# A change to a kernel

A Trainium2 kernel in Tile. Each change is traced through the code before it is run; then its result is given, and at the end why.

## The inputs

From the reference program:

~~~python
D_MODEL = 1024
BATCH = 1
SEQ = 2048
DEPTH = 1
N_MIXERS = 2
EPS = 1e-6
ATT_Q_HEADS = 16
ATT_KV_HEADS = 4
ATT_GROUP = ATT_Q_HEADS // ATT_KV_HEADS
ATT_HEAD_DIM = 64
WINDOW = 128
ATT_BLOCK = 128
REL_BUCKETS = 32
REL_MAX_DIST = 128
RET_HEADS = 4
RET_QK_DIM = D_MODEL // RET_HEADS
RET_V_DIM = 2 * RET_QK_DIM
RET_CHUNK = 128
ROPE_BASE = 10000.0
FFN_HIDDEN = -(-8 * D_MODEL // (3 * 256)) * 256
kernel_name = 'hybrid_swa_sink_retention_encoder'
_drawn_inputs = setup_inputs
def setup_inputs(seed: int = 0) -> dict:
    key = jax.random.key(seed)
    ks = jax.random.split(key, 20)
    D = D_MODEL
    n_att = (DEPTH + N_MIXERS - 1) // N_MIXERS
    n_ret = DEPTH // N_MIXERS
    f32 = jnp.float32
    def w(k, shape, fan_in, scale=1.0):
        return jax.random.normal(k, shape, f32) * (scale * fan_in ** -0.5)
    att_qkv_w = (ATT_Q_HEADS + 2 * ATT_KV_HEADS) * ATT_HEAD_DIM
    ret_in_w = 2 * RET_HEADS * RET_QK_DIM + 2 * RET_HEADS * RET_V_DIM
    gam = 1.0 - np.exp(np.linspace(math.log(1 / 32), math.log(1 / 512), RET_HEADS))
    base_logit = jnp.asarray(np.log(gam / (1.0 - gam)), f32)
    return {
        'x': jax.random.normal(ks[0], (BATCH, SEQ, D), f32),
        'c': jax.random.normal(ks[1], (BATCH, D), f32),
        'rel_bias': jax.random.normal(ks[2], (REL_BUCKETS, ATT_Q_HEADS), f32) * 0.5,
        'att_w_qkv': w(ks[3], (n_att, D, att_qkv_w), D),
        'att_w_o': w(ks[4], (n_att, ATT_Q_HEADS * ATT_HEAD_DIM, D), ATT_Q_HEADS * ATT_HEAD_DIM),
        'att_sink': jax.random.normal(ks[5], (n_att, ATT_Q_HEADS), f32),
        'ret_w_in': w(ks[6], (n_ret, D, ret_in_w), D),
        'ret_w_o': w(ks[7], (n_ret, RET_HEADS * RET_V_DIM, D), RET_HEADS * RET_V_DIM),
        'ret_decay_fwd': base_logit[None] + 0.1 * jax.random.normal(ks[8], (n_ret, RET_HEADS), f32),
        'ret_decay_bwd': base_logit[None] + 0.1 * jax.random.normal(ks[9], (n_ret, RET_HEADS), f32),
        'ada_w': w(ks[10], (DEPTH, D, 6 * D), D, 0.5),
        'ada_b': 0.02 * jax.random.normal(ks[11], (DEPTH, 6 * D), f32),
        'mix_norm_pre': 1.0 + 0.05 * jax.random.normal(ks[12], (DEPTH, D), f32),
        'mix_norm_post': 1.0 + 0.05 * jax.random.normal(ks[13], (DEPTH, D), f32),
        'ffn_norm_pre': 1.0 + 0.05 * jax.random.normal(ks[14], (DEPTH, D), f32),
        'ffn_norm_post': 1.0 + 0.05 * jax.random.normal(ks[15], (DEPTH, D), f32),
        'ffn_w_in': w(ks[16], (DEPTH, D, 2 * FFN_HIDDEN), D),
        'ffn_w_out': w(ks[17], (DEPTH, FFN_HIDDEN, D), FFN_HIDDEN),
    }
def setup_inputs(seed=0):
    import zlib
    import numpy as np
    out = dict(_drawn_inputs(seed))
    spreads = {}
    factors = {'att_sink': 8.0,
     'mix_norm_pre': 4.959,
     'mix_norm_post': 3.444,
     'ffn_norm_pre': 3.089,
     'ffn_norm_post': 4.093}
    for name, (base, spread) in spreads.items():
        noise = np.random.default_rng([zlib.crc32(name.encode()), seed]).standard_normal(out[name].shape)
        drawn = base * np.exp(spread * noise) if base else spread * noise
        out[name] = __import__('jax').numpy.asarray(drawn.astype(out[name].dtype))
    for name, factor in factors.items():
        out[name] = (out[name] * factor).astype(out[name].dtype)
    return out
~~~

## The kernel

This version passes the check below. Parts that the changes do not touch are left out, as marked.

~~~python
from contextlib import ExitStack
import numpy as np
import concourse.bass as bass
import concourse.tile as tile
from concourse import mybir
from concourse._compat import with_exitstack
from concourse.masks import make_identity
F32 = mybir.dt.float32
F32R = mybir.dt.float32r
AF = mybir.ActivationFunctionType
ALU = mybir.AluOpType
PSUM = bass.MemoryType.PSUM
DRAM = bass.MemoryType.DRAM
P = 128
S = 2048
D = 1024
KT = D // P
CH = 512
NCH = S // CH
NB = S // P
JB = CH // P
HEADS = 16
KVH = 4
GRP = 4
DH = 64
WIN = 128
QKV_N = (HEADS + 2 * KVH) * DH
NQ = QKV_N // P
HID = 2816
HT = HID // P
HALF = 1024
CPH = HALF // CH
EPS = 1e-6
RLEN = 4 * P - 1
NBUCK = 32
QW = P // GRP
KEYS = 2 * WIN + QW
PRW = 3 * P + 1
ROWS = (0, 2, 1, 3)
NORD = [8, 9, 0, 1, 2, 3, 4, 10, 11, 5, 6, 7]
WAVE = 7
C1 = WAVE * P
C2 = QKV_N - C1
FILL = 17.9
LAG = 2
SLACK = 2
HOLD = 1
PARTS = ((2, 3, 3, 3), (3, 3, 3, 2))
LAST = (1, 3)
SPLIT = ((1, 0), (1, 1), (1, 2), (1, 3))
MD = max(max(p) for p in PARTS)
OPERANDS = ("b11", "t2", "b21", "t3", "t1", "t4", "b22")
def f(ap):
    return ap.bitcast(F32)
@with_exitstack
def encoder_layer(ctx, tc, a):
    nc = tc.nc
    out = a["out"]
    act, dve, pool, pe, sp = nc.scalar, nc.vector, nc.gpsimd, nc.tensor, nc.sync
    def open_pool(stack, name, bufs=1, side="left", space=None):
        kw = {"space": space} if space is not None else {"side": side}
        return stack.enter_context(tc.tile_pool(name=name, bufs=bufs, reuse_waits="tile", **kw) if space is not DRAM
                                   else tc.tile_pool(name=name, bufs=bufs, space=DRAM))
    const = open_pool(ctx, "const")
    dram = open_pool(ctx, "dram", space=DRAM)
    q_d = [[dram.tile([P, JB * GRP, P], F32, name=f"q_d{c}_{g}") for g in range(KVH)] for c in range(NCH)]
    k_d = [[dram.tile([P, 2, CH], F32, name=f"k_d{c}_{g}") for g in range(KVH)] for c in range(NCH)]
    v_d = [[dram.tile([P, JB, P], F32, name=f"v_d{c}_{g}") for g in range(KVH)] for c in range(NCH)]
    o_d = [[dram.tile([P, KT, P], F32, name=f"o_d{c}_{b}") for b in range(JB)] for c in range(NCH)]
    x1_d = [[dram.tile([P, D], F32, name=f"x1_d{c}_{b}") for b in range(JB)] for c in range(NCH)]
    n_d = [dram.tile([JB, P, D], F32, name=f"n_d{c}") for c in range(CPH)]
    part_of = [[(p, k) for p, m in enumerate(PARTS[i]) for k in range(m)] for i in range(S // HALF)]
    g_d = [[{n: dram.tile([P, 2 if (i, part_of[i][j][0]) in SPLIT else 1, CH], F32, name=f"g_d{i}_{j}_{n}") for n in OPERANDS + ("b12",)}
            for j in range(HT // 2)] for i in range(S // HALF)]
    row_d = [dram.tile([KT, P], F32, name=f"row_d{i}") for i in range(3)]
    hd_d = [[{n: dram.tile([P, CH], F32, name=f"hd_d{i}_{j}_{n}") for n in OPERANDS if n[0] == "t"}
             for j in range(KT // 2)] for i in range(S // HALF)]
    h2_d = [dram.tile([P, KT, CH], F32, name=f"h2_d{c}") for c in range(NCH)]
    tab_d = dram.tile([HEADS, RLEN], F32, name="tab_d")
    mod = const.tile([P, 48], F32, name="mod")
    adab = const.tile([P, 48], F32, name="adab")
    gains = const.tile([P, 4, KT], F32, name="gains")
    nsink = const.tile([P, KVH], F32, name="nsink")
    ones = const.tile([P, P], F32R, name="ones")
    ident = const.tile([P, P], F32, name="ident")
    epsc = const.tile([P, 1], F32, name="epsc")
    coef = const.tile([P, 4, KT], F32, name="coef")
# ... lines 88 to 91 left out
    def rstd_of(alloc, psp, ptag, acc, tag, r=None, direct=False):
        sums = acc if isinstance(acc, list) else [acc]
        n = sums[0].shape[1]
        ps = psp.tile([P, CH], F32, tag=ptag, name=f"nst{tag}")[:, :n]
        if direct or len(sums) > 1:
            for i, sq in enumerate(sums):
                newest["sums"] = pe.matmul(ps, f(ones), sq, start=i == 0, stop=i == len(sums) - 1).ins
        else:
            halves = ev.tile([P, 2, CH], F32R, tag="e", name=f"nhl{tag}")
            hi, lo = halves[:, 0], halves[:, 1]
            dve.tensor_copy(hi, acc)
            dve.tensor_tensor(lo, acc, f(hi), ALU.subtract)
            pe.matmul(ps, ones, hi, start=True, stop=False)
            pe.matmul(ps, ones, lo, start=False, stop=True)
        t = alloc(f"nt{tag}")[:, :n]
        if r is None:
            r = alloc(f"nr{tag}")[:, :n]
        act.activation(r, ps, AF.Ln, bias=epsc)
        act.activation(r, r, AF.Exp, scale=-0.5)
        act.activation(t, r, AF.Square)
        dve.scalar_tensor_tensor(t, ps, EPS, t, ALU.add, ALU.mult)
        dve.tensor_scalar(t, t, -0.5, 1.5, ALU.mult, ALU.add)
        newest["norm"] = dve.tensor_tensor(r, r, t, ALU.mult).ins
        return r
    def rot(pl, tag, bufs):
        return lambda name: pl.tile([P, CH], F32, tag=tag, name=name, bufs=bufs)
    def three(ps, w, h, first=False, last=False):
        pe.matmul(ps, w[0], h[0], start=first, stop=False)
        pe.matmul(ps, w[0], h[1], start=False, stop=False)
        pe.matmul(ps, w[1], h[0], start=False, stop=last)
    def split(hi, lo, src, eng):
        act.copy(hi, src)
        return eng.tensor_tensor(lo, src, f(hi), ALU.subtract).ins
    oend = ExitStack()
    com = ExitStack()
    xs = open_pool(oend, "xs", 8)
    hs = open_pool(oend, "hs", 12)
    op = open_pool(oend, "op", 2)
    ev = open_pool(com, "ev", 2)
    squared = op.tile([P, 4, CH], F32, tag="o", name="squared")
    normed = op.tile([P, 4, CH], F32, tag="o", name="normed")
    cb = normed.rearrange("p a b -> p (a b)")[:, :D]
    turn_of_square = iter(range(10 ** 6))
    def square_at():
        return squared[:, next(turn_of_square) % 4]
    class Chunk:
        def __init__(self, c):
            self.c, self.hh = c, [None] * KT
            self.xt = [xs.tile([P, CH], F32, tag="x", name=f"x{c}_{k}") for k in range(KT)]
            for k in range(KT):
                sp.dma_start(self.xt[k], a["xT"][c, :, k, :])
        def squares(self, engs=(pool, dve)):
            c = self.c
            acc = normed[:, 2]
            for k in range(KT):
                if k == 0:
                    act.activation(acc, self.xt[k], AF.Square)
                else:
                    sq = square_at()
                    act.activation(sq, self.xt[k], AF.Square)
                    engs[k % 2].tensor_tensor(acc, acc, sq, ALU.add)
            self.acc = acc
        def squares0(self):
            sq = [ev.tile([P, GRP, CH], F32, tag="eq", name=f"nsq0_{i}", bufs=2) for i in range(2)]
            sq = [sq[k // GRP][:, k % GRP] for k in range(KT)]
            for k in range(KT):
                act.activation(sq[k], self.xt[k], AF.Square)
                if k % 2:
                    dve.tensor_tensor(sq[k - 1], sq[k - 1], sq[k], ALU.add)
            self.acc = sq[::2]
        def norm(self, psp, ptag):
            self.r = rstd_of(lambda name: square_at(), psp, ptag, self.acc, f"a{self.c}", normed[:, 3])
        def h(self, k):
            return self.scale(k), self.halves(k)
        def scale(self, k):
            xt = self.xt[k]
            return dve.scalar_tensor_tensor(xt, xt, coef[:, 0, k:k + 1], self.r, ALU.mult, ALU.mult).ins
        def halves(self, k):
            xt, c = self.xt[k], self.c
            pair = hs.tile([P, 2, CH], F32R, tag="h", name=f"h{c}_{k}")
            hi, lo = pair[:, 0], pair[:, 1]
            self.hh[k] = (hi, lo)
            act.activation(hi, xt, AF.Identity, bias=mod[:, k:k + 1])
            return dve.scalar_tensor_tensor(lo, xt, mod[:, k:k + 1], f(hi), ALU.add, ALU.subtract).ins
    pairs = {}
    def evac(c, n, ps, psp, ptag):
        if n < KT:
            g, e = n // 2, n % 2
            if (c, g) not in pairs:
                pairs[c, g] = ev.tile([P, 2, JB * GRP, 2, QW], F32R, tag="eq", name=f"eq{c}_{g}", bufs=2)
            t = pairs[c, g]
            hi, lo = (t[:, i, :, e, :].rearrange("p (b s) r -> p b s r", b=JB) for i in range(2))
            src = ps.rearrange("p (b t) -> p b t", t=P)[:, :, ::-1].rearrange("p b (s r) -> p b s r", r=QW)
            act.activation(hi, src, AF.Copy, scale=DH ** -0.5)
            newest["evac"] = dve.scalar_tensor_tensor(lo, src, DH ** -0.5, f(hi), ALU.mult, ALU.subtract).ins
            pairs[c, g, e] = True
            if (c, g, 1 - e) in pairs:
                for j in range(2):
                    for i in range(2):
                        (act if c < 2 else sp).dma_start(q_d[c][g][i * DH:(i + 1) * DH, :, 2 * j * QW:2 * (j + 1) * QW],
                                     f(t[j * DH:(j + 1) * DH, i]).rearrange("p b e r -> p b (e r)"))
            return
        t = ev.tile([P, 2, CH], F32R, tag="e", name=f"e{c}_{n}")
        if n < KT + 2:
            split(t[:, 0], t[:, 1], ps, dve)
            for j in range(2):
                for d in range(2):
                    sp.dma_start(k_d[c][2 * (n - KT) + j][d * DH:(d + 1) * DH], f(t[j * DH:(j + 1) * DH]))
        else:
            vt = ev.tile([P, CH], F32, tag="vt", name=f"vt{c}_{n}", bufs=1)
            act.copy(vt, ps)
            pv = psp.tile([P, CH], F32, tag=ptag, name=f"pvt{c}_{n}")
            for j in range(JB):
                pe.transpose(pv[:, j * P:(j + 1) * P], vt[:, j * P:(j + 1) * P], ident)
            t = t.rearrange("p a b -> p (a b)").rearrange("p (g j i d) -> p g j i d", g=2, j=JB, i=2)
            s = pv.rearrange("p (j g d) -> p g j d", j=JB, g=2)
            for g in range(2):
                act.copy(t[:, g, :, 0, :], s[:, g])
                dve.tensor_tensor(t[:, g, :, 1, :], s[:, g], f(t[:, g, :, 0, :]), ALU.subtract)
                sp.dma_start(v_d[c][2 * (n - KT - 2) + g], f(t[:, g].rearrange("p j i d -> p j (i d)")))
    with ExitStack() as pa:
        w1 = open_pool(pa, "w1", side="right")
        wave = ExitStack()
        raws = open_pool(wave, "raws0", 14, side="right")
        psA = open_pool(pa, "psA", 8, space=PSUM)
        still = ev.tile([P, CH], F32, tag="vt", name="still", bufs=1).bitcast(F32R)
        dve.memset(f(still), 0.0)
        unread = psA.tile([P, CH], F32, tag="mm", name="unread")
        def keep_busy(n):
            for _ in range(n):
                pe.matmul(unread, ones, still, start=True, stop=True)
        keep_busy(14)
        cs = raws.tile([P, D], F32, tag="raw", name="cs")[:KT, :P]
        act.dma_start(cs, a["c"].rearrange("b (k p) -> (b k) p", p=P))
        silu = act.activation(cs, cs, AF.Silu).ins
        with tc.issue_after(silu):
            act.dma_start(row_d[2], cs)
        tc.keep_in_program_order(act.preload_act_table_set("natural_log_exp_and_others"))
        ch0 = Chunk(0)
        for i in range(2):
            pc = psA.tile([P, CH], F32, tag="mm", name=f"pcb{i}")
            for j in range(GRP):
                k = GRP * i + j
                pe.matmul(pc[:, j * P:(j + 1) * P], ident[:KT, k:k + 1].to_broadcast([KT, P]), cs, start=True, stop=True)
            if i:
                dve.tensor_copy(cb[:, CH:], pc)
# ... lines 238 to 241 left out
        def ada_load(t, pl):
            w = pl.tile([P, D], F32, tag="raw", name=f"ada{t}")
            sp.dma_start(w, a["ada_w"][t])
            return t, w
        def ada_reduce(t, w):
            dve.tensor_tensor_reduce(w, w, cb, 1.0, adab[:, t:t + 1], ALU.mult, ALU.add, mod[:, t:t + 1])
        wres = {}
        def w_piece(k, i):
            pl, lo_c, n = (w2, C1, C2) if i else (w1, 0, C1)
            w = raws.tile([P, D], F32, tag="raw", name=f"wqkv{k}_{i}")
            sp.dma_start(w[:, :n], a["w_qkv"][k, :, lo_c:lo_c + n])
            t = pl.tile([P, 2, n], F32R, name=f"w{i}_{k}")
            newest["split"] = split(t[:, 0], t[:, 1], w[:, :n], (dve, pool)[i])
            for j in range(n // P):
                wres[k, NORD[lo_c // P + j]] = (t[:, 0, j * P:(j + 1) * P], t[:, 1, j * P:(j + 1) * P])
            if i:
                wres[k, "v"] = (t[:, 0, :2 * P], t[:, 1, :2 * P])
        with tc.issue_after(silu):
            ch0.squares0()
        ch0.norm(psA, "mm")
        with tc.issue_after(newest["sums"]):
            keep_busy(24)
        steps = []
        pss = {n: psA.tile([P, CH], F32, tag="mm", name=f"psq0_{n}") for n in NORD[:WAVE]}
        for k in range(KT):
            with tc.issue_after(steps[max(k - 2, 0)][0]) if k >= 1 else ExitStack():
                ada_reduce(*ada_load(8 + k, raws))
                ada_reduce(*ada_load(k, raws))
                w_piece(k, 0)
            dve.scalar_tensor_tensor(coef[:, 0, k:k + 1], mod[:, 8 + k:9 + k], 1.0, gains[:, 0, k:k + 1],
                                     ALU.add, ALU.mult)
            with tc.issue_after(steps[k - 2][1]) if k >= 2 else ExitStack():
                steps.append(ch0.h(k))
            for n in NORD[:WAVE]:
                three(pss[n], wres[k, n], ch0.hh[k], k == 0, k == KT - 1)
        for n in NORD[:WAVE]:
            evac(0, n, pss[n], psA, "mm")
        wave.close()
        raws = open_pool(pa, "raws", 4, side="right")
        w2 = open_pool(pa, "w2", side="right")
        for k in range(KT):
            w_piece(k, 1)
        ch1 = Chunk(1)
        ch1.squares()
        vt = {}
        def v_tile(ch, i):
            c = ch.c
            ps = psA.tile([P, CH], F32, tag="mm", name=f"psv{c}_{i}")
# ... lines 290 to 294 left out
            if i == 0:
                vt[c] = [ev.tile([P, 2, CH], F32R, tag="e", name=f"e{c}_v{m}").rearrange("p a b -> p (a b)")
# ... lines 297 to 305 left out
        def qkv_tile(ch, n):
            if n >= KT + 2:
                return v_tile(ch, n - KT - 2)
            ps = psA.tile([P, CH], F32, tag="mm", name=f"psq{ch.c}_{n}")
            for k in range(KT):
                three(ps, wres[k, n], ch.hh[k], k == 0, k == KT - 1)
            evac(ch.c, n, ps, psA, "mm")
        waiting, left = [], list(range(2 * KT, 5 * KT))
        def late_ada(n, keep):
            with tc.issue_after(newest["norm"]):
                while len(waiting) > keep:
                    ada_reduce(*waiting.pop(0))
            for _ in range(min(n, len(left))):
                waiting.append(ada_load(left.pop(0), raws))
        for i, n in enumerate(NORD[WAVE:]):
            qkv_tile(ch0, n)
            if i == 1:
                ch1.norm(psA, "mm")
            if i >= 1:
                ch1.h(2 * i - 2)
                ch1.h(2 * i - 1)
            if i >= 2:
                late_ada(min(i - 1, 2), 2)
        for i, n in enumerate(NORD[WAVE:] + NORD[:WAVE]):
            qkv_tile(ch1, n)
            late_ada(2, 2 if left else 0)
            if i == 0:
                ch2 = Chunk(2)
                ch2.squares()
            if i == 5:
                ch2.norm(psA, "mm")
            if 7 <= i < 11:
                ch2.h(2 * i - 14)
                ch2.h(2 * i - 13)
            if i == 0:
                with tc.issue_after(newest["split"]):
                    for r, h in enumerate(ROWS):
                        pool.dma_start(nsink[r * QW:(r + 1) * QW],
                                       bass.AP(tensor=a["sink"].tensor, offset=a["sink"].offset + h, ap=[[0, QW], [GRP, KVH]]))
                pool.tensor_scalar(nsink, nsink, -1.0, 1.0, ALU.mult, ALU.mult)
                rb = ev.tile([NBUCK + 1, HEADS], F32, tag="rb", name="rb", bufs=1)
                oh = ev.tile([P, CH], F32, tag="vt", name="oh", bufs=1)[:NBUCK + 1, :RLEN]
                tb = oh[:HEADS]
                pool.memset(rb, 1.0)
                with tc.issue_after(newest["split"]):
                    pool.dma_start(rb[:NBUCK], a["rel_bias"])
                    pool.dma_start(oh, a["onehot"])
                pst = psA.tile([P, CH], F32, tag="mm", name="pst")
                pe.matmul(pst[:HEADS, :RLEN], rb, oh, start=True, stop=True)
                act.copy(tb, pst[:HEADS, :RLEN])
                sp.dma_start(tab_d, tb)
    att = ExitStack()
    qkv = open_pool(att, "qkv", 2, side="right")
    bp = open_pool(att, "bp", side="right")
    sm = open_pool(att, "sm", 4, side="right")
    pp = open_pool(att, "pp", side="right")
    ptp = open_pool(att, "ptp", 4, side="right")
    ob = open_pool(att, "ob", 2, side="right")
    wsr = open_pool(com, "wsr", 2)
    ws = open_pool(com, "ws", 2)
    ada_late = open_pool(com, "adal", 2)
    psf = ExitStack()
    psF = open_pool(psf, "psF", 2, space=PSUM)
    psS = open_pool(att, "psS", 2, space=PSUM)
# ... lines 370 to 372 left out
    def load_bias(g):
        bt = bp.tile([P, KEYS], F32, name=f"bias{g}")
        t0 = tab_d[g * GRP:(g + 1) * GRP]
        for i, h in enumerate(ROWS):
            sp.dma_start(bt[i * QW:(i + 1) * QW], bass.AP(tensor=t0.tensor, offset=t0.offset + h * RLEN + 3 * QW,
                                                          ap=[[1, QW], [1, KEYS]]))
        bias[g] = bt
    probs = [pp.tile([P, GRP, PRW], F32, name=f"pr_{i}") for i in range(LAG + 1)]
    for pr in probs:
        pool.memset(pr, 0.0)
    def ends_of(pr, first, step, n):
        t = pr[:, 0, :1]
        return bass.AP(tensor=t.tensor, offset=t.offset + first, ap=[list(t.ap[0]), [step, n]])
    loaded = {}
    def load_qkv(c, g):
        q = qkv.tile([P, JB * GRP, P], F32R, tag="q", name=f"q{c}_{g}")
        sp.dma_start(f(q), q_d[c][g])
        kk = qkv.tile([P, 2, 6 * P], F32R, tag="k", name=f"k{c}_{g}")
        v = qkv.tile([P, 6, P], F32R, tag="v", name=f"v{c}_{g}")
        if c > 0:
            sp.dma_start(f(kk[:, :, :P]), k_d[c - 1][g][:, :, CH - P:])
            sp.dma_start(f(v[:, 0]), v_d[c - 1][g][:, JB - 1])
        sp.dma_start(f(kk[:, :, P:P + CH]), k_d[c][g])
        sp.dma_start(f(v[:, 1:1 + JB]), v_d[c][g])
        if c < NCH - 1:
            sp.dma_start(f(kk[:, :, P + CH:]), k_d[c + 1][g][:, :, :P])
            sp.dma_start(f(v[:, 1 + JB]), v_d[c + 1][g][:, 0])
        loaded[c, g] = (q, kk, v)
    class Unit:
        def __init__(self, c, g, jb):
            self.c, self.g, self.jb = c, g, jb
            b = JB * c + jb
            self.j0 = 1 if b == 0 else 0
            self.j1 = 2 if b == NB - 1 else 3
            self.u = f"{b}_{g}"
            self.first = None
        def scores(self):
            g, jb, u, j0, j1 = self.g, self.jb, self.u, self.j0, self.j1
            q, kk, _ = loaded[self.c, g]
            pr = probs[(KVH * JB * self.c + JB * g + jb) % len(probs)]
            nm = sm.tile([P, GRP], F32, tag="nm", name=f"nm{u}")
            rs = sm.tile([P, GRP], F32, tag="rs", name=f"rs{u}")
            starts = [P - QW * (i + 1) for i in range(GRP)]
            spans = [(max(s, j0 * P), min(s + KEYS, j1 * P)) for s in starts]
            sinks = ends_of(pr, spans[0][1], PRW + spans[1][1] - spans[0][1], GRP)
            pool.tensor_scalar(sinks, nsink[:, g:g + 1].to_broadcast([P, GRP]), 1.0, 1.0, ALU.mult, ALU.mult)
            for i, (lo, hi) in enumerate(spans):
                n = hi - lo
                ps = psS.tile([P, CH], F32, tag="s", name=f"s{u}_{i}")
                qs = q[:, jb * GRP + i, :]
                for e in range(2):
                    m = pe.matmul(ps[:, :n], qs, kk[:, e, jb * P + lo:jb * P + hi], start=e == 0, stop=e == 1)
                    if i == e == 0:
                        self.first = m.ins
                dve.tensor_tensor_reduce(pr[:, i, lo:hi], ps[:, :n], bias[g][:, lo - starts[i]:hi - starts[i]], -1.0,
                                         nsink[:, g:g + 1], ALU.add, ALU.min, nm[:, i:i + 1])
                act.activation(pr[:, i, lo:hi + 1], pr[:, i, lo:hi + 1], AF.Exp, bias=nm[:, i:i + 1], scale=-1.0,
                               accum_out=rs[:, i:i + 1])
# ... lines 431 to 436 left out
        def values(self):
            c, g, jb, u, j0, j1, pr = self.c, self.g, self.jb, self.u, self.j0, self.j1, self.pr
            v = loaded[c, g][2]
            po = psV.tile([P, CH], F32, tag="o", name=f"o{u}")
            for jj in range(j0, j1):
                pt = psT.tile([P, CH], F32, tag="t", name=f"t{u}_{jj}")
                for i in range(GRP):
                    pe.transpose(pt[:, i * P:(i + 1) * P], pr[:, i, jj * P:(jj + 1) * P], ident)
                phi = ptp.tile([P, CH], F32R, tag="phi", name=f"phi{u}_{jj}")
                plo = ptp.tile([P, CH], F32R, tag="plo", name=f"plo{u}_{jj}")
# ... lines 447 to 450 left out
            low = ob.tile([DH, CH], F32, tag="low", name=f"low{u}")
            of = ob.tile([DH, GRP, P], F32, tag="of", name=f"of{u}")
# ... lines 453 to 458 left out
    def fill_qkv(ch, nxt):
        for i, n in enumerate([8, 9, 10, 11] + list(range(8))):
            ni = NORD.index(n)
            raw = wsr.tile([P, KT, P], F32, tag="raw", name=f"wsr{ch.c}_{n}")
            newest["wsr"] = sp.dma_start(raw, a["w_qkv"][:, :, ni * P:(ni + 1) * P].rearrange("k p c -> p k c")).ins
            w = ws.tile([P, 2, KT, P], F32R, tag="w", name=f"ws{ch.c}_{n}", bufs=2)
            split(w[:, 0], w[:, 1], raw, pool)
            ps = psF.tile([P, CH], F32, tag="mm", name=f"psq{ch.c}_{n}")
# ... lines 467 to 488 left out
    def make_row(col, dst, scratch, i, pg):
        pe.transpose(pg[:KT, :P], col, ident)
        t = scratch[:KT, :P]
        act.copy(t, pg[:KT, :P])
        sp.dma_start(row_d[i], t)
        sp.dma_start(dst, bass.AP(tensor=row_d[i].tensor, offset=row_d[i].offset, ap=[[0, P], [1, D]]))
    def rstd_col(pl, ss, tag):
        v, r, t = (pl.tile([P, 1], F32, tag=n, name=f"{n}{tag}", bufs=3) for n in ("v", "r", "t"))
        if len(ss) == 2:
            dve.scalar_tensor_tensor(v, ss[0], EPS, ss[1], ALU.add, ALU.add)
        else:
            dve.tensor_scalar(v, ss[0], EPS, None, ALU.add)
        act.activation(r, v, AF.Ln)
        act.activation(r, r, AF.Exp, scale=-0.5)
        dve.scalar_tensor_tensor(t, r, v, r, ALU.mult, ALU.mult)
        dve.tensor_scalar(t, t, -0.5, 1.5, ALU.mult, ALU.add)
        dve.tensor_tensor(r, r, t, ALU.mult)
        return r
    class TokenBlock:
        def __init__(self, c, b, apart=False, lo=pool, late=False):
            self.late = late
            self.c, self.b, self.u = c, b, f"{c}_{b}"
            if apart:
                t = [nq.tile([P, D], F32, tag="n", name=f"ol{self.u}_{i}", bufs=5).bitcast(F32R) for i in range(2)]
            else:
                t = op.tile([P, 2, D], F32R, tag="o", name=f"ol{self.u}")
                t = [t[:, 0], t[:, 1]]
            sp.dma_start(f(t[1]), o_d[c][b].rearrange("p k t -> p (k t)"))
            split(t[0], t[1], f(t[1]), lo)
            self.o = [i.rearrange("p (k t) -> p k t", k=KT) for i in t]
        def begin(self):
            self.x = (xq if self.late else yq).tile([P, D], F32, tag="x", name=f"xr{self.u}", bufs=2)
            sp.dma_start(self.x, a["x"][self.c, self.b])
            self.z = yq.tile([P, D], F32, tag="z", name=f"z{self.u}", bufs=3)
            self.ss = yq.tile([P, 3], F32, tag="ss", name=f"so{self.u}", bufs=3)
        def product(self, ps, i, k):
            w = wo_s[i, k]
            hi, lo = (t[:, k] for t in self.o)
            pe.matmul(ps, hi, w[0], start=k == 0, stop=False)
            pe.matmul(ps, hi, w[1], start=False, stop=False)
            pe.matmul(ps, lo, w[0], start=False, stop=k == KT - 1)
        def evac(self, ps, i):
            if i == 0:
                self.begin()
            sq = yq.tile([P, CH], F32, tag="sq", name=f"ysq{self.u}_{i}", bufs=1)
            act.activation(sq, ps, AF.Square, scale=D ** -0.5, accum_out=self.ss[:, i:i + 1])
            dve.tensor_tensor(self.z[:, i * CH:(i + 1) * CH], ps, g1row[:, i * CH:(i + 1) * CH], ALU.mult)
        def ends(self):
# ... lines 537 to 542 left out
            if c < CPH:
                self.n = nq.tile([P, D], F32, tag="n", name=f"n{self.u}", bufs=5)
# ... lines 545 to 548 left out
        def fill(self, hold=None, between=None):
            for i in range(2):
                ps = psF.tile([P, CH], F32, tag="mm", name=f"py{self.u}_{i}")
# ... lines 552 to 561 left out
    def turned(src, c, k, alloc):
        ps = psF.tile([P, CH], F32, tag="mm", name=f"ph{c}_{k}")
        for b in range(JB):
            pe.transpose(ps[:, b * P:(b + 1) * P], src(b), ident)
        h = alloc(f"h2_{c}_{k}")
        act.activation(h, ps, AF.Identity, bias=mod[:, 24 + k:25 + k], scale=coef[:, 2, k:k + 1])
        sp.dma_start(h2_d[c][:, k, :], h)
        return h
    def fillers_qkv():
        box = {}
        def third():
            box[3] = Chunk(3)
            return box[3]
        yield from fill_qkv(ch2, third)
        yield from fill_qkv(box[3], None)
    def differences(b11, b12, b21, b22, give, engs=(pool, dve)):
        give("b11", b11)
        give("b21", b21)
        engs[0].tensor_tensor(b11, b12, b11, ALU.subtract)
        engs[1].tensor_tensor(b12, b22, b12, ALU.subtract)
        give("t3", b12)
        give("t1", b11)
        give("b22", b22)
        engs[0].tensor_tensor(b22, b22, b11, ALU.subtract)
        give("t2", b22)
        engs[1].tensor_tensor(b21, b21, b22, ALU.subtract)
        give("t4", b21)
    def pair_steps(c, k0, hs_, alloc, engs=(pool, dve)):
        first = [alloc(f"ld{c}_{k0 + e}") for e in range(2)]
        for e in range(2):
            sp.dma_start(first[e], h2_d[c - 1][:, k0 + e, :])
        differences(first[0], hs_[0], first[1], hs_[1],
                    lambda n, t: sp.dma_start(hd_d[c // CPH][k0 // 2][n], t) if n[0] == "t" else None, engs)
    def turns(c, blocks):
        for k0 in range(0, KT, 2):
            hs_ = [turned(lambda b: blocks[b].n[:, k * P:(k + 1) * P], c, k,
                          lambda name: nq.tile([P, CH], F32, tag="h", name=name, bufs=4)) for k in (k0, k0 + 1)]
            if c % CPH:
                pair_steps(c, k0, hs_, lambda name: nq.tile([P, CH], F32, tag="f", name=name, bufs=2), (pool, pool))
            yield 4
    def fillers_o():
        before = None
        for c in range(NCH - 1):
            while done < (c + 1) * KVH * JB:
                yield None
            blocks = []
            for b in range(JB):
                blocks.append(TokenBlock(c, b))
                yield from blocks[b].fill((lambda: units[-1].first) if c == NCH - 2 and b >= JB - HOLD else None, before)
            before = turns(c, blocks) if c < CPH else None
        for x in final:
            yield from x.fill()
    def proj_raw(i, m):
        raw = ada_late.tile([P, D], F32, tag="raw", name=f"wor{i}_{m}").rearrange("p (e c) -> p e c", e=2)
        sp.dma_start(raw, a["w_o"][2 * m:2 * m + 2, :, i * CH:(i + 1) * CH].rearrange("e p c -> p e c"))
        return i, m, raw
    def proj_split(i, m, raw):
        for e in range(2):
            if i == 0 and m < 2:
                w = [xs.tile([P, CH], F32, tag="x", name=f"wo{i}_{m}_{e}_{j}").bitcast(F32R) for j in range(2)]
            else:
                w = hs.tile([P, 2, CH], F32R, tag="h", name=f"wo{i}_{m}_{e}")
                w = [w[:, 0], w[:, 1]]
            split(*w, raw[:, e], (dve, pool)[e])
            wo_s[i, 2 * m + e] = w
    def output_weights():
        raws_ = [proj_raw(0, 0), proj_raw(0, 1)]
        yield
        for i in range(4):
            proj_split(*raws_.pop(0))
            if i < 2:
                raws_.append(proj_raw(0, 2 + i))
            yield
    class Budget:
        def __init__(self, gen):
            self.gen, self.due = gen, 0.0
        def pull(self, t, behind=None):
            self.due += t
            with tc.issue_after(behind) if behind is not None else ExitStack():
                self.run()
        def run(self):
            while self.gen is not None and self.due > 0:
                try:
                    t = next(self.gen)
                    if t is None:
                        self.due = 0.0
                        return
                    self.due -= t
                except StopIteration:
                    self.gen = None
        def drain(self):
            self.pull(1e9)
# ... lines 654 to 659 left out
    def filling():
# ... lines 661 to 673 left out
        g1row = yq.tile([P, D], F32, name="g1row")
        make_row(coef[:, 1, :], g1row, yq.tile([P, CH], F32, tag="sq", name="growt0", bufs=1), 0,
                 psF.tile([P, CH], F32, tag="mm", name="pgrow0"))
# ... lines 677 to 711 left out
    def temp(name, tag="t", bufs=None):
        return tmp.tile([P, CH], F32, tag=tag, name=name, bufs=bufs)
    def last_blocks(bs):
        blocks = [TokenBlock(NCH - 1, b, late=True) for b in bs]
        for x in blocks:
            for i in range(2):
                ps = psC.tile([P, CH], F32, tag="p", name=f"py{x.u}_{i}")
                for k in range(KT):
                    x.product(ps, i, k)
                x.evac(ps, i)
            x.ends()
    class Operands:
        def __init__(self, name, m, src):
            self.u, self.m, self.src = name, m, src
            self.ops = {n: [None] * m for n in OPERANDS}
        def slot(self, n, k):
            pl = hA if n in ("b11", "t2") else b21p if n == "b21" else t3p if n in ("t3", "t1") else hB
            t = pl.tile([P, 2, CH], F32R, tag=n, name=f"h{n}{self.u}_{k}")
            self.ops[n][k] = (t[:, 0], t[:, 1])
            return self.ops[n][k]
        def put(self, n, k, src):
            split(*self.slot(n, k), src, dve)
        def load(self, *names):
            for n in names:
                for k in range(self.m):
                    hi, lo = self.slot(n, k)
                    sp.dma_start(f(lo), self.src(n, k))
                    split(hi, lo, f(lo), dve)
    class Block:
        STEPS = tuple(zip(("a11", "s2", "a12", "s3", "s1", "a22", "s4"), OPERANDS))
        def __init__(self, ops, i, u, wa, wb):
            self.ops, self.u, m = ops, u, ops.m
            pl = wi[(i + 1) % 2 if i or ops.u != "0" else 0]
            raw = pl.tile([P, 2, 2 * m, P], F32, tag="raw", name=f"wir{u}")
# ... lines 746 to 748 left out
            sm_ = {n: pl.tile([P, m, P], F32, tag=n, name=f"{n}_{u}", bufs=1) for n in ("s1", "s2", "s4")}
# ... lines 750 to 756 left out
            for e, (n, _) in enumerate(self.STEPS):
                side = int(e >= 3 and ww[1] is not None)
                w = ww[side].tile([P, 2, m, P], F32R, tag="w", bufs=wbufs[side], name=f"w{n}_{u}")
                split(w[:, 0], w[:, 1], src[n], dve)
                self.w[n] = w
        def step(self, i):
            an, bn = self.STEPS[i]
            w, h, m = self.w[an], self.ops.ops[bn], self.ops.m
            ps = psC.tile([P, CH], F32, tag="p", name=f"pc{i}_{self.u}")
            for k in range(m):
                three(ps, (w[:, 0, k], w[:, 1, k]), h[k], k == 0, k == m - 1)
            self.take(i, ps)
# ... lines 769 to 772 left out
        def give(n, t, keep):
            d = g_d[hf][j][n]
            if not parted:
                sp.dma_start(d[:, 0], t)
                return
            hi = temp(f"gh{hf}_{j}_{n}").bitcast(F32R)
            lo = (temp(f"gl{hf}_{j}_{n}") if keep else t).bitcast(F32R)
            split(hi, lo, t, dve)
            q = act if (hf, j) == (S // HALF - 1, HT // 2 - 1) else sp
            q.dma_start(d[:, 0], f(hi))
            q.dma_start(d[:, 1], f(lo))
# ... lines 784 to 800 left out
        def __init__(self, half, t, hf):
            super().__init__(half, t, f"i{half.u}_{t}", a["w_in"][t], a["w_in"][HT + t])
            self.t, self.got, self.hf = t, {}, hf
# ... lines 804 to 828 left out
        def done(self, i, j, v):
            if i == 0:
                act.activation(v, v, AF.Silu)
            self.got[i, j] = v
            if (1 - i, j) in self.got:
                sa, b = self.got[0, j], self.got[1, j]
                pool.tensor_tensor(sa, sa, b, ALU.mult)
                hidden[self.t, j] = sa
                if self.t % 2 and len(self.got) == 4:
                    give_pair(self.hf, self.t // 2)
    def interleaved(pair, nxt, end=iter(())):
        for i in range(7):
            for b in pair:
                b.step(i)
            next(end, None)
            if nxt is not None:
                nxt.load(OPERANDS[i])
    first_src, first_w, first_g = [], {}, {}
    def first_weights():
        raws, m = [], PARTS[0][0]
        for k in range(m):
            raws.append([hA.tile([P, 2, CH], F32R, tag="b11", name=f"wr0_{k}_{e}") for e in range(2)])
# ... lines 851 to 853 left out
        for k in range(m):
            a11, a12, a21, a22 = [f(raws[k][e])[:, i] for i in range(2) for e in range(2)]
            s1 = f(hA.tile([P, 2, CH], F32R, tag="t2", name=f"ws0_{k}"))[:, 0]
# ... lines 857 to 860 left out
        for i in range(2):
            for k in range(m):
                t = b21p.tile([P, 2, CH], F32R, tag="b21", name=f"g0_{i}_{k}")
# ... lines 864 to 867 left out
        for i, n in enumerate(("a12", "s1", "a11")):
            for k, src in enumerate(first_src):
                t = t3p.tile([P, 2, CH], F32R, tag="t3" if i < 2 else "t1", name=f"wo0_{n}_{k}")
# ... lines 871 to 878 left out
    def late_h():
        todo = [(c, k) for c in range(CPH, NCH) for k in range(KT)]
        got = {}
        def fetch():
            if todo:
                c, k = todo.pop(0)
                n = got[c, k] = cbp.tile([P, CH], F32, tag="cb", name=f"ln{c}_{k}", bufs=2)
                sp.dma_start(n.rearrange("p (b d) -> p b d", b=JB),
                             n_d[c - CPH][:, :, k * P:(k + 1) * P].rearrange("b p d -> p b d"))
        def turn(c, k):
            n = got.pop((c, k))
            h = turned(lambda b: n[:, b * P:(b + 1) * P], c, k, temp)
            fetch()
            return h
# ... lines 893 to 906 left out
    def half_ops(hf):
        return Operands(str(hf), K2, lambda n, k: hd_d[hf][k][n] if n[0] == "t" else
                        h2_d[hf * CPH + int(n[2]) - 1][:, 2 * k + (n[1] == "2"), :])
# ... lines 910 to 913 left out
    held = Hidden(half, 0, 0)
# ... lines 915 to 924 left out
    def gate():
        for i in range(2):
            cb = cbp.tile([P, CH], F32, tag="cb", name=f"cb{i}", bufs=2)
            sp.dma_start(cb, bass.AP(tensor=row_d[2].tensor, offset=row_d[2].offset + i * CH, ap=[[0, P], [1, CH]]))
            for t in range(5 * KT, 6 * KT):
                w = temp(f"ada{t}_{i}")
                sp.dma_start(w, a["ada_w"][t, :, i * CH:(i + 1) * CH])
                yield
                dve.tensor_tensor_reduce(w, w, cb, 1.0, (mod if i else adab)[:, t:t + 1], ALU.mult, ALU.add, mod[:, t:t + 1])
        dve.tensor_tensor(coef[:, 3, :], mod[:, 40:48], gains[:, 3, :], ALU.mult)
        yield
# ... lines 936 to 951 left out
    PRODUCTS = (("a12", "b21", "a", (0, 0)), ("s1", "t1", "b", (1, 1)), ("a11", "b11", "a", (0, 0)), ("s2", "t2", "a", (0, 1)),
                ("s3", "t3", "a", (1, 1)), ("a22", "t4", "a", (1, 0)), ("s4", "b22", "b", (0, 1)))
    FRESH = 3
    PLAIN = (("a11", "b11"), ("a12", "b21"), ("a21", "b12"), ("a22", "b22"))
    WB, GB = 11, 12
# ... lines 957 to 966 left out
    def names(part, i):
        return (PLAIN if part == LAST else PRODUCTS)[i][:2]
    class Weights:
        def __init__(self):
            self.at, self.n, self.src, self.w = 3, len(first_w), first_src, first_w
        def load(self, hf, p):
            self.src = []
            for k in range(PARTS[hf][p]):
                u = f"{hf}_{p}_{k}"
                j = sum(PARTS[hf][:p]) + k
                raw = rp.tile([P, 2, 2, CH], F32, tag=f"raw{k}", name=f"wr{u}")
# ... lines 978 to 982 left out
                s1 = rp.tile([P, CH], F32, tag=f"s{k}", name=f"ws{u}")
# ... lines 984 to 986 left out
        def put(self, n=1):
            for _ in range(n):
# ... lines 989 to 995 left out
                for k, src in enumerate(self.src):
                    t = wo.tile([P, 2, CH], F32R, tag=f"w{self.n % WB}", name=f"wo{hf}_{p}_{name}_{k}")
# ... lines 998 to 1004 left out
    class Grams:
        def __init__(self):
            self.at, self.n, self.g = 2, len(first_g), first_g
        def load(self, n=1):
            for _ in range(n):
# ... lines 1010 to 1013 left out
                for k in range(PARTS[hf][p]):
                    d = g_d[hf][sum(PARTS[hf][:p]) + k][names((hf, p), i)[1]]
                    t = gp.tile([P, 2, CH], F32R, tag=f"g{self.n % GB}", name=f"g{hf}_{p}_{i}_{k}")
# ... lines 1017 to 1025 left out
    def product(hf, p, i, b):
        m = PARTS[hf][p]
        _, _, tag, at = PRODUCTS[i]
        if i < FRESH:
            bank[tag, b] = psO.tile([P, CH], F32, tag=tag, name=f"po{hf}_{p}_{i}_{b}")
# ... lines 1031 to 1037 left out
        if (hf, b, at) in z:
            y = z[hf, b, at]
            dve.tensor_tensor(y, ps, y, ALU.add)
        else:
            pl = (zC if at[0] else zB) if hf else zA
            y = z[hf, b, at] = pl.tile([P, CH], F32, tag=f"z{at[0]}{at[1]}", name=f"z{hf}_{b}_{at[0]}{at[1]}", bufs=JB)
            act.copy(y, ps)
    grow = zB.tile([P, D], F32, name="grow")
    def plain(j, b):
        hf, p = LAST
        for i in range(2):
            ps = psO.tile([P, CH], F32, tag="ab"[i], name=f"pl{j}_{b}_{i}")
# ... lines 1050 to 1059 left out
    def finish(hf, j, b):
        c = hf * CPH + j
        x1 = yp.tile([P, D], F32, tag="x1", name=f"x1_{c}_{b}", bufs=4)
# ... lines 1063 to 1065 left out
        ss = yp.tile([P, 2], F32, tag="ss", name=f"ss{c}_{b}", bufs=3)
        ys = [z[hf, b, (i, j)] for i in range(2)]
        for i in range(2):
            sq = yp.tile([P, CH], F32, tag="sq", name=f"sq{c}_{b}_{i}", bufs=2)
# ... lines 1070 to 1077 left out
    def ahead(gens):
        for x in gens[:2]:
            next(x)
        yield
        for n, x in enumerate(gens):
            for y in gens[n + 2:n + 3]:
                next(y)
            next(x)
            yield
            next(x)
            yield
# ... lines 1089 to 1093 left out
    for hf, p in parts[:-1]:
# ... lines 1095 to 1104 left out
        if (hf, p) == (0, 0):
            with tc.issue_after(latest[0]):
                make_row(coef[:, 3, :], grow, yp.tile([P, CH], F32, tag="sq", name="growt1", bufs=2), 1,
                         psO.tile([P, CH], F32, tag="a", name="pgrow1"))
# ... lines 1109 to 1116 left out
        for _ in last[n]:
            pass
def _bucket(n):
    for lim, b in ((8, n), (12, 8), (16, 9), (23, 10), (32, 11), (46, 12), (64, 13), (91, 14)):
        if n < lim:
            return b
    return 15
def _onehot():
    t = np.zeros((NBUCK + 1, RLEN), np.float32)
    for i in range(RLEN):
        rel = i - (2 * P - 1)
        t[_bucket(abs(rel)) + (NBUCK // 2 if rel > 0 else 0), i] = 1.0
        if abs(rel) > WIN:
            t[NBUCK, i] = -1e30
    return t
def kernel(x, c, rel_bias, att_w_qkv, att_w_o, att_sink, ret_w_in, ret_w_o, ret_decay_fwd, ret_decay_bwd,
# ... lines 1133 to 1135 left out
    def tiles(w):
        w = np.asarray(w)
        return w.reshape(w.shape[0] // P, P, w.shape[1] // P, P).transpose(2, 1, 0, 3)
    def cols(v):
        return np.asarray(v).reshape(-1, P).T
# ... lines 1141 to 1157 left out
    aps = {k: nc.dram_tensor(k, v.shape, F32, kind="ExternalInput").ap() for k, v in arrays.items()}
    aps["out"] = nc.dram_tensor("out", (NCH, JB, P, D), F32, kind="ExternalOutput").ap()
# ... lines 1160 to 1165 left out
~~~

## The check

Each version is built for the chip and then run in the instruction-level simulator with its race detector on. The run must end, and the outputs must be finite and agree with the reference within bounds. A version can fail by a data race, a semaphore race, a deadlock, NaN or inf, wrong values, a read of memory that it has not written, or a refusal by the build. The simulator fills memory that was never written with NaN and refuses most reads of bytes that still belong to an earlier tile. Tile gives a tile its slot at its first write; tiles of one tag take their slots in the order in which the code first writes them, while other ready work may be reordered; a deadlock over slots is found when the kernel is built. The race detector takes semaphore waits and drains, with what follows from them, as order. Queue order serves between TensorE's matmuls and transposes, except in the row-tile case below; on another engine it does not order a compute instruction's write after an earlier compute instruction's read, whatever the distance. It also counts as data races, when nothing orders them, two engines on one PSUM bank and 32-partition quadrant, reads included; two matmuls from different row tiles of one tiling mode into one bank and quadrant; and two Pool instructions in which different Q7 cores both read or both write the same 16 partitions, the cores being counted from each operand's start partition. A wait on an engine's compute instruction covers its earlier compute instructions. Most reads of SBUF or PSUM bytes last written under another tensor's name are refused, padding included.

## Change 1, to the kernel above

~~~diff
--- before.py
+++ after.py
@@ -64,7 +64,7 @@
     const = open_pool(ctx, "const")
     dram = open_pool(ctx, "dram", space=DRAM)
     q_d = [[dram.tile([P, JB * GRP, P], F32, name=f"q_d{c}_{g}") for g in range(KVH)] for c in range(NCH)]
-    k_d = [[dram.tile([P, 2, CH], F32, name=f"k_d{c}_{g}") for g in range(KVH)] for c in range(NCH)]
+    k_d = [[dram.tile([DH, 2, CH], F32, name=f"k_d{c}_{g}") for g in range(KVH)] for c in range(NCH)]
     v_d = [[dram.tile([P, JB, P], F32, name=f"v_d{c}_{g}") for g in range(KVH)] for c in range(NCH)]
     o_d = [[dram.tile([P, KT, P], F32, name=f"o_d{c}_{b}") for b in range(JB)] for c in range(NCH)]
     x1_d = [[dram.tile([P, D], F32, name=f"x1_d{c}_{b}") for b in range(JB)] for c in range(NCH)]
@@ -158,9 +158,11 @@
                 act.activation(sq[k], self.xt[k], AF.Square)
                 if k % 2:
                     dve.tensor_tensor(sq[k - 1], sq[k - 1], sq[k], ALU.add)
-            self.acc = sq[::2]
-        def norm(self, psp, ptag):
-            self.r = rstd_of(lambda name: square_at(), psp, ptag, self.acc, f"a{self.c}", normed[:, 3])
+                if k % 4 == 3:
+                    dve.tensor_tensor(sq[k - 3], sq[k - 3], sq[k - 1], ALU.add)
+            self.acc = sq[::4]
+        def norm(self, psp, ptag, direct=False):
+            self.r = rstd_of(lambda name: square_at(), psp, ptag, self.acc, f"a{self.c}", normed[:, 3], direct)
         def h(self, k):
             return self.scale(k), self.halves(k)
         def scale(self, k):
@@ -188,15 +190,14 @@
             if (c, g, 1 - e) in pairs:
                 for j in range(2):
                     for i in range(2):
-                        (act if c < 2 else sp).dma_start(q_d[c][g][i * DH:(i + 1) * DH, :, 2 * j * QW:2 * (j + 1) * QW],
+                        sp.dma_start(q_d[c][g][i * DH:(i + 1) * DH, :, 2 * j * QW:2 * (j + 1) * QW],
                                      f(t[j * DH:(j + 1) * DH, i]).rearrange("p b e r -> p b (e r)"))
             return
         t = ev.tile([P, 2, CH], F32R, tag="e", name=f"e{c}_{n}")
         if n < KT + 2:
             split(t[:, 0], t[:, 1], ps, dve)
             for j in range(2):
-                for d in range(2):
-                    sp.dma_start(k_d[c][2 * (n - KT) + j][d * DH:(d + 1) * DH], f(t[j * DH:(j + 1) * DH]))
+                sp.dma_start(k_d[c][2 * (n - KT) + j], f(t[j * DH:(j + 1) * DH]))
         else:
             vt = ev.tile([P, CH], F32, tag="vt", name=f"vt{c}_{n}", bufs=1)
             act.copy(vt, ps)
@@ -239,16 +240,20 @@
                 act.copy(cb[:, :CH], pc)
         sp.dma_start(adab, a["ada_b"])
         sp.dma_start(gains, a["gains"])
-        def ada_load(t, pl):
+        def ada_load(t, pl, q=sp):
             w = pl.tile([P, D], F32, tag="raw", name=f"ada{t}")
-            sp.dma_start(w, a["ada_w"][t])
+            q.dma_start(w, a["ada_w"][t])
             return t, w
         def ada_reduce(t, w):
             dve.tensor_tensor_reduce(w, w, cb, 1.0, adab[:, t:t + 1], ALU.mult, ALU.add, mod[:, t:t + 1])
         wres = {}
+        early = [f(hs.tile([P, 2, CH], F32R, tag="h", name=f"wqkv{k}_1")).rearrange("p a b -> p (a b)") for k in range(KT // 2)]
         def w_piece(k, i):
             pl, lo_c, n = (w2, C1, C2) if i else (w1, 0, C1)
-            w = raws.tile([P, D], F32, tag="raw", name=f"wqkv{k}_{i}")
+            if i and k < len(early):
+                w = early[k]
+            else:
+                w = raws.tile([P, D], F32, tag="raw", name=f"wqkv{k}_{i}")
             sp.dma_start(w[:, :n], a["w_qkv"][k, :, lo_c:lo_c + n])
             t = pl.tile([P, 2, n], F32R, name=f"w{i}_{k}")
             newest["split"] = split(t[:, 0], t[:, 1], w[:, :n], (dve, pool)[i])
@@ -266,8 +271,10 @@
         for k in range(KT):
             with tc.issue_after(steps[max(k - 2, 0)][0]) if k >= 1 else ExitStack():
                 ada_reduce(*ada_load(8 + k, raws))
-                ada_reduce(*ada_load(k, raws))
+                shift = ada_load(k, raws)
                 w_piece(k, 0)
+            with tc.issue_after(steps[k - 1][1]) if k >= 1 else ExitStack():
+                ada_reduce(*shift)
             dve.scalar_tensor_tensor(coef[:, 0, k:k + 1], mod[:, 8 + k:9 + k], 1.0, gains[:, 0, k:k + 1],
                                      ALU.add, ALU.mult)
             with tc.issue_after(steps[k - 2][1]) if k >= 2 else ExitStack():
@@ -277,8 +284,8 @@
         for n in NORD[:WAVE]:
             evac(0, n, pss[n], psA, "mm")
         wave.close()
+        w2 = open_pool(pa, "w2", side="right")
         raws = open_pool(pa, "raws", 4, side="right")
-        w2 = open_pool(pa, "w2", side="right")
         for k in range(KT):
             w_piece(k, 1)
         ch1 = Chunk(1)
@@ -316,22 +323,22 @@
                 while len(waiting) > keep:
                     ada_reduce(*waiting.pop(0))
             for _ in range(min(n, len(left))):
-                waiting.append(ada_load(left.pop(0), raws))
+                waiting.append(ada_load(left.pop(0), raws, pool))
         for i, n in enumerate(NORD[WAVE:]):
             qkv_tile(ch0, n)
-            if i == 1:
-                ch1.norm(psA, "mm")
+            if i == 0:
+                ch1.norm(psA, "mm", True)
             if i >= 1:
                 ch1.h(2 * i - 2)
                 ch1.h(2 * i - 1)
             if i >= 2:
-                late_ada(min(i - 1, 2), 2)
-        for i, n in enumerate(NORD[WAVE:] + NORD[:WAVE]):
+                late_ada(2 + (i == 4), 2)
+        for i, n in enumerate(NORD):
             qkv_tile(ch1, n)
-            late_ada(2, 2 if left else 0)
+            late_ada(3, 2 if left else 0)
             if i == 0:
                 ch2 = Chunk(2)
-                ch2.squares()
+                ch2.squares((dve, dve))
             if i == 5:
                 ch2.norm(psA, "mm")
             if 7 <= i < 11:
@@ -390,12 +397,15 @@
         kk = qkv.tile([P, 2, 6 * P], F32R, tag="k", name=f"k{c}_{g}")
         v = qkv.tile([P, 6, P], F32R, tag="v", name=f"v{c}_{g}")
         if c > 0:
-            sp.dma_start(f(kk[:, :, :P]), k_d[c - 1][g][:, :, CH - P:])
+            for d in range(2):
+                sp.dma_start(f(kk[d * DH:(d + 1) * DH, :, :P]), k_d[c - 1][g][:, :, CH - P:])
             sp.dma_start(f(v[:, 0]), v_d[c - 1][g][:, JB - 1])
-        sp.dma_start(f(kk[:, :, P:P + CH]), k_d[c][g])
+        for d in range(2):
+            sp.dma_start(f(kk[d * DH:(d + 1) * DH, :, P:P + CH]), k_d[c][g])
         sp.dma_start(f(v[:, 1:1 + JB]), v_d[c][g])
         if c < NCH - 1:
-            sp.dma_start(f(kk[:, :, P + CH:]), k_d[c + 1][g][:, :, :P])
+            for d in range(2):
+                sp.dma_start(f(kk[d * DH:(d + 1) * DH, :, P + CH:]), k_d[c + 1][g][:, :, :P])
             sp.dma_start(f(v[:, 1 + JB]), v_d[c + 1][g][:, 0])
         loaded[c, g] = (q, kk, v)
     class Unit:
~~~

### Trace

1. The hunks, in order.
- a. `k_d` shrinks to [64, 2, 512]; `evac` stores it once per head; `load_qkv` loads it into both partition halves of `kk`.
- b. `squares0` adds a second level of sums, `self.acc = sq[::4]`; `norm` gains `direct`.
- c. `q_d` stores all move to `sp`.
- d. `ada_load` gains a queue argument.
- e. Four `early` tiles from pool `hs`, tag "h" (12 slots), stage `w_piece(k, 1)` for k = 0..3.
- f. In the wave loop, `ada_reduce` of the shift moves behind `steps[k-1][1]`.
- g. `w2` opens before `raws`.
- h. Late ada loads go on `pool`; `ch1.norm` moves to i == 0 and is direct; `late_ada` counts change (tag "raw", 4 slots); ch1's tile order becomes `NORD`; `ch2.squares` adds on `dve` only.

2. k_d (a). Before, rows 0..63 and 64..127 of `k_d[c][2*(n-KT)+j]` both received `t[j*DH:(j+1)*DH]`. Now one copy [64, 2, 512] is stored, matching the source shape. The loads write `kk[d*64:(d+1)*64, :, P:P+CH]` for d = 0, 1 from that copy; the edge loads have shape [64, 2, 128] on both sides. All 128 partitions of `kk` hold the same data as before. n = 8, 9 with j = 0, 1 cover g = 0..3. Dtypes are F32 on both sides through `f`, so no cast is needed.

3. squares0 (b). k=1: sq0 += sq1. k=3: sq2 += sq3, then sq0 += sq2. k=5: sq4 += sq5. k=7: sq6 += sq7, sq4 += sq6. `sq[::4]` is [sq0, sq4], length 2, so `rstd_of` takes the matmul branch: start on i=0, stop on i=1. All eight squares are counted once; both inputs of each add start at partition 0.

4. Direct norm (h). `direct` is the seventh positional parameter after `r`, as called. `sums = [acc]`, so one matmul `pe.matmul(ps, f(ones), sq, start=True, stop=True)` with `acc = normed[:, 2]`, F32 [128, 512] in SBUF: 512 columns, one bank. `ch1.squares()` writes `normed[:, 2]` before it in program order. `r = normed[:, 3]` overwrites ch0's r, whose readers (`scale(k)` of ch0) are all traced in the wave loop. `newest["norm"]` is set at i == 0, before `late_ada` at i == 2.

5. Shift reorder (f). `halves(k)` reads `mod[:, k:k+1]`; `ada_reduce(*shift)` writes it and is traced before `ch0.h(k)`. `steps[k-1]` exists for k ≥ 1. The edge points from reduce(k) to halves(k-1), which needs reduce(k-1) and earlier steps only, so it runs backwards in k with no cycle. The wave's raw pool has 14 slots against three tiles per trip, and the shift tile is read within its own trip.

6. Early tiles (e), slots. Tag "h" first writes in code order: h0_0..h0_7 (8), then early0..3 in `w_piece(k, 1)` (4), total 12, equal to the slots. Each early tile is [128, 1024] F32 as viewed; C2 = 1536 − 896 = 640 columns are written by the DMA and the same `w[:, :n]` are read by `split`. The split needs `w2` space, which follows the close of the wave pool, not an "h" slot. h1_0..h1_3 (i = 1, 2) take the early slots after those splits. h1_4..h1_7 need h0_* released, after `qkv_tile(ch0, 7)` at i = 4; the same need existed at twelve slots without early tiles, and ch0's tiles wait on nothing from ch1.h for slots. Does queue order trap h1_4 (traced at i=3) ahead of ch0's last evac? Other ready work may be reordered, so a slot-blocked write is not placed ahead of it. The DMA's destination is an F32 view and its source F32; the Trainium skill ("DMA: Bandwidth & Descriptors") ties casts to GpSimd when dtypes differ, and here they match as viewed.

7. Pool order (g). `w2` has 8 tiles of 2·640·4 = 5120 B, 40 KiB; `raws` 4·4096 B = 16 KiB. The sum is unchanged; only the stacking differs.

8. late_ada counts (h), tag "raw" with 4 slots. `left` holds 16..39, 24 entries. `w_piece(4..7, 1)` take four raw tiles first and release them after their splits.
- ch0 loop, i=2: no reduce, load 16, 17; waiting 2.
- i=3: waiting 2 is not above 2; load 18, 19; waiting 4.
- i=4: reduce 16, 17; load 20, 21, 22; waiting 5 (18..22).
- ch1 i=0: reduce 18, 19, 20; load 23, 24, 25; waiting 5. Left then has 14.
- i=1..4: three reduced and three loaded each; left 11, 8, 5, 2.
- i=5: reduce to 2, load 38, 39; left empty.
- i=6: keep 0, all four reduced.
All 24 are reduced by i=6, inside twelve trips.

9. Five tiles are waiting in program order against four slots. Is it a deadlock? The fifth load (22) needs a slot freed by reduce 18. Reduce 18 needs load 18, `cb`, `adab`, and is issued after `newest["norm"]` (ch1's norm, i == 0 of the ch0 loop). None of these depends on load 22. So reduce 18 runs, its slot frees, and load 22 proceeds. The same holds for each trip: of the loads, reduce t needs only load t, and load t+4 needs reduce t. At ch1 i=5, `late_ada` precedes `ch2.norm`; at i=6 the reduces of 36..39 follow ch2's norm, which needs `ch2.squares` and a "mm" slot, no raw slot. Loads 38, 39 need reduces 34, 35, traced at i=5 behind ch1's norm. The chain is acyclic.

10. Pool queue neighbours. The loads sit beside the splits of `w_piece(k, 1)`, the `nsink` DMAs and the `rb`/`oh` work. A load waiting at the head of the Pool queue for reduce t−4 holds later Pool work; that reduce is on `dve` and needs nothing from Pool except earlier loads. `ch2.squares((dve, dve))` takes ch2's adds off Pool, so ch2's norm has no Pool step. Each load is 128 contiguous rows of 4096 B, F32 to F32, legal on that queue. Tile supplies the waits between each DMA and its reduce.

11. ch1 order `NORD` (h). It is a permutation of 0..11, and `wres` holds both pieces by then. q pairs: (0,1), (2,3), then 4, 10, 11, 5, then (6,7); "eq" has 2 slots and pair (4,5) alone is open across the v tiles. v tile 10 precedes 11, as `vt[c]` needs. `v_tile` is partly left out. Tag "e" (2 slots): tiles 8, 9 release after their stores; `ch2.norm` at i=5 takes one and frees it before the v tiles at i=7 take both. `oh` at i=0 uses tag "vt", whose earlier holder `still` is done after `keep_busy`.

12. q stores on `sp` (c). Same access patterns, another issuing queue; Tile derives their waits from the tiles.

13. Weighing. Values are preserved in steps 2, 3 and 4, and no new read lacks a writer. The riskiest new item is five outstanding "raw" tiles on four slots, closed by `ada_reduce(*waiting.pop(0))` depending only on its own load and a norm that needs no raw slot; next is the exact fill of twelve "h" slots, closed by the splits freeing `early`. The residual risk is a deadlock at build or a refusal of the F32 staging view. The forecast is a pass.

Verdict before the run: it passes the check (chance of passing: 72 in 100).

### Result

The version passed the check. It also gave the right result on a Trainium2 chip.

## Why change 1 passed

A near version deadlocked:

~~~text
DeadlockException: Deadlock detected!
Tile x2_0_1217 (needed by I-1225, InstDMACopy from kernel.py::142) is waiting for a slot of tag 'x' of pool 'xs' (bufs=8); all of that tag's slots are held by x1_0_877, x1_1_878, x1_2_879, x1_3_880, x1_4_881, x1_5_882, x1_6_883, x1_7_884.
Tile ada20_1172 (needed by I-1173, InstDMACopy from kernel.py::245) is waiting for a slot of tag 'raw' of pool 'raws' (bufs=4); all of that tag's slots are held by ada16_1087, ada17_1089, ada18_1127, ada19_1129.
Tile nhla1_968 (needed by I-969, InstTensorCopy from kernel.py::102) is waiting for a slot of tag 'e' of pool 'ev' (bufs=2); all of that tag's slots are held by e0_v0_957, e0_v1_958.
[cut]
~~~

From that version to this one:

~~~diff
--- before.py
+++ after.py
@@ -162,6 +162,6 @@
                     dve.tensor_tensor(sq[k - 3], sq[k - 3], sq[k - 1], ALU.add)
             self.acc = sq[::4]
-        def norm(self, psp, ptag):
-            self.r = rstd_of(lambda name: square_at(), psp, ptag, self.acc, f"a{self.c}", normed[:, 3])
+        def norm(self, psp, ptag, direct=False):
+            self.r = rstd_of(lambda name: square_at(), psp, ptag, self.acc, f"a{self.c}", normed[:, 3], direct)
         def h(self, k):
             return self.scale(k), self.halves(k)
@@ -328,5 +328,5 @@
             qkv_tile(ch0, n)
             if i == 0:
-                ch1.norm(psA, "mm")
+                ch1.norm(psA, "mm", True)
             if i >= 1:
                 ch1.h(2 * i - 2)
~~~

The weakest place is the move of `ch1.norm` from `i == 1` to `i == 0`. In ch0's loop `NORD[WAVE:]` is 10, 11, 5, 6, 7. `v_tile` takes both slots of tag "e" (pool `ev`, 2 slots) under `if i == 0:`; the near message names the holders `e0_v0_957, e0_v1_958`. They likely stay held until tile 11 has filled and stored them (those lines are left out).

A non-direct `rstd_of` with a single sum allocates `halves = ev.tile([P, 2, CH], F32R, tag="e", ...)`. At `i == 0` that is a third "e" tile: `nhla1_968` waits, so ch1's `r` is never made. The other two waits follow from the printed code: `scale` and `halves` never release x1_0..x1_7, and `ada_reduce` of 16..19 is issued after `newest["norm"]`. The message is cut before the edge back to tile 11; it is likely a slot or queue order behind the norm.

`ch1.norm(psA, "mm", True)` takes `if direct or len(sums) > 1:` and feeds `acc` straight to one matmul, with no "e" tile. The rule comes from the code and the message: two slots cannot serve a third tile while their release is stuck behind it. The earlier passing kernel ran the same non-direct norm at `i == 1`, after tile 11.

The trace in hindsight. The forecast was right, but the trace missed the deciding risk. Step 4 checked the direct branch for values, shape and bank, and never noted that it skips the tag "e" tile `nhla1` while the two v tiles hold both slots. Step 11 checked tag "e" only for `ch2.norm`. Step 13 ranked the "raw" and "h" slots as riskiest; in the near run the "raw" wait was likely a consequence of the blocked norm. One clause is false: step 10 says the reduce needs nothing from Pool except earlier loads, but the reduces issued after ch1's norm also need the Pool adds of `ch1.squares()`, which keeps `(pool, dve)`. Those adds are traced before the late loads. Step 11 rested on left-out `v_tile` lines, step 6 on reordering by the builder. The result settles both closing doubts: no slot deadlock, no refusal of the `early` view.

To carry over. When a call such as `norm` moves to an earlier trip of a loop, list the pool tags its helper allocates on each branch and count which tiles of those tags are still held at the new point, especially tiles opened in one trip and finished in the next.
